# A change to a kernel

A Trainium2 kernel in Tile. Each change is traced through the code before it is run; then its result is given, and at the end why.

## The inputs

From the reference program:

~~~python
D_MODEL = 1024
BATCH = 1
SEQ = 256
DEPTH = 2
CHUNK = 64
HG_HEADS = 4
HG_DK = 128
HG_W = HG_HEADS * HG_DK
RET_HEADS = 4
RET_DK = 128
RET_DV = 256
RET_QK = RET_HEADS * RET_DK
RET_V = RET_HEADS * RET_DV
ML_HEADS = 4
ML_DK = 128
ML_DV = 256
ML_QK = ML_HEADS * ML_DK
ML_V = ML_HEADS * ML_DV
CONV_W = 4
D_FF = 4 * D_MODEL
EPS = 1e-6
GATE_CAP = 15.0
ROPE_BASE = 10000.0
N_EVEN = (DEPTH + 1) // 2
N_ODD = DEPTH // 2
EVEN_IN = 4 * HG_W + 2 * RET_QK + 2 * RET_V
EVEN_OUT = HG_W + RET_V
ODD_IN = 2 * ML_QK + 2 * ML_V + 2 * ML_HEADS
DEPTH_2 = 1
N_HEADS = 8
HEAD_DIM = 128
ATTN_WIDTH = N_HEADS * HEAD_DIM
CONV_WIDTH = 1024
CONV_K = 3
MOBA_BLOCK = 256
MOBA_TOPK = 3
Q_CHUNK = 8
N_BUCKETS = 32
MAX_DISTANCE = 128
IN_WIDTHS = (ATTN_WIDTH, ATTN_WIDTH, ATTN_WIDTH, ATTN_WIDTH,
             CONV_WIDTH, CONV_WIDTH, CONV_WIDTH, CONV_WIDTH,
             D_MODEL, D_MODEL)
IN_COLS = sum(IN_WIDTHS)
IN_OFFSETS = tuple(int(o) for o in np.cumsum(IN_WIDTHS)[:-1])
def setup_inputs(seed=0):
    out = dict(first_inputs(seed))
    for name, value in second_inputs(seed + 1).items():
        if name != "x":
            out[name + "_2"] = value
    return out
def setup_inputs(seed=0):
    import zlib
    import numpy as np
    out = dict(_drawn_inputs(seed))
    spreads = {}
    factors = {'hg_lower_bound': 2.934,
     'od_conv_b': 7.458,
     'norm_g_2': 8.0,
     'rel_bias_2': 64.0,
     'w_o_attn_2': 3.774}
    for name, (base, spread) in spreads.items():
        noise = np.random.default_rng([zlib.crc32(name.encode()), seed]).standard_normal(out[name].shape)
        drawn = base * np.exp(spread * noise) if base else spread * noise
        out[name] = __import__('jax').numpy.asarray(drawn.astype(out[name].dtype))
    for name, factor in factors.items():
        out[name] = (out[name] * factor).astype(out[name].dtype)
    return out
~~~

## The kernel

This version passes the check below. Parts that the changes do not touch are left out, as marked.

~~~python
import math
from contextlib import ExitStack
import numpy as np
import concourse.bass as bass
import concourse.tile as tile
from concourse import mybir
from concourse._compat import with_exitstack
F32 = mybir.dt.float32
F32R = mybir.dt.float32r
U32 = mybir.dt.uint32
AF = mybir.ActivationFunctionType
ALU = mybir.AluOpType
AX = mybir.AxisListType
D = 1024
S = 256
EPS = 1e-6
NEG = -1.0e30
# ... lines 18 to 25 stand in the diff
SPREAD = 4000.0
MARGIN = 400.0
LEAD = 7000.0
LAST = -1.0
TABLES = {AF.Sigmoid: "s", AF.Tanh: "s", AF.Exp: "e", AF.Ln: "l", AF.Sqrt: "q"}
class Job:
    def __init__(self, gen):
        self.gen = gen
        self.wake = 0.0
        self.emitted = False
        self.done = False
class Sched:
    TO_PE, FROM_PE, OTHER = 260.0, 310.0, 160.0
    SAME = {"p": 0.0, "v": 130.0, "a": 40.0, "g": 100.0, "d": 0.0}
    def __init__(self):
        self.E = {"a": 0.0, "v": 0.0, "g": 0.0, "p": 0.0}
# ... lines 42 to 71 left out
    def op(self, e, cost, writes=(), reads=()):
        st = self.E[e]
        if e != "p":
            st = max(st, self.t - 3000.0)
        for ap in reads:
            nm, lo, hi = self.span(ap)
            for l, h, t, w in self.W.get(nm, ()):
                if l < hi and lo < h:
                    st = max(st, t + self.lat(w, e))
        for ap in writes:
            nm, lo, hi = self.span(ap)
            for tab in (self.W, self.R):
                for l, h, t, w in tab.get(nm, ()):
                    if l < hi and lo < h:
                        st = max(st, t + self.lat(w, e))
        f = st + cost
        for ap in writes:
            nm, lo, hi = self.span(ap)
            self.W[nm] = [r for r in self.W.get(nm, ()) if not (lo <= r[0] and r[1] <= hi)] + [(lo, hi, f, e)]
            self.R[nm] = [r for r in self.R.get(nm, ()) if not (lo <= r[0] and r[1] <= hi)]
        for ap in reads:
            nm, lo, hi = self.span(ap)
            self.R[nm] = [r for r in self.R.get(nm, ()) if r[3] != e or not (lo <= r[0] and r[1] <= hi)] \
# ... lines 95 to 100 left out
    def reuse(self, tag, bufs, ap):
        ring = self.ring.setdefault(tag, [])
        ring.append(ap)
        if len(ring) > bufs:
            old = ring.pop(0).tensor.name
            acc = self.W.get(old, []) + self.R.get(old, [])
            self.W[ap.tensor.name] = [(0, 1 << 20, t, w) for l, h, t, w in acc]
    def came(self, ap, t):
        nm, lo, hi = self.span(ap)
        self.W[nm] = self.W.get(nm, []) + [(lo, hi, t, "d")]
    def start(self, gen):
        j = Job(gen)
        self.jobs.append(j)
        if self.cur is None:
            self.step(j)
        return j
    def step(self, j):
        self.cur = j
        self.fin = self.t
        try:
            d = next(j.gen)
            j.emitted = d == LAST
# ... lines 123 to 126 left out
        except StopIteration:
            j.emitted = j.done = True
# ... lines 129 to 135 left out
    def finish(self, j):
        while not j.emitted:
            self.t = max(self.t, min(k.wake for k in self.jobs))
            self.run()
# ... lines 140 to 154 left out
    def w(self, i, T, k0, n):
        return self.p[i][:, T, k0:k0 + n, :]
# ... lines 157 to 178 left out
    def w(self, i, T, k0, n):
        return self.p[k0 // 4][:, T, k0 % 4:k0 % 4 + n, i, :]
# ... lines 181 to 188 left out
def tile_model(ctx: ExitStack, tc: tile.TileContext, I: dict, out: bass.AP, stop=None):
    nc = tc.nc
    sc = Sched()
    cpool = ctx.enter_context(tc.tile_pool(name="const", bufs=1))
# ... lines 193 to 202 left out
    def s4(dt=F32, n=1024):
        return pool.tile([128, n], dt, tag="s4", bufs=10, name=nm("s4_"))
    def s2(dt=F32, n=512):
        return pool.tile([128, n], dt, tag="s2", bufs=8, name=nm("s2_"))
    def small(n=8):
        return pool.tile([128, 16], F32, tag="sm", bufs=24, name=nm("sm_"))
    def mmb():
        t = psum.tile([128, 512], F32, tag="mm", bufs=4, name=nm("mm_"))
        sc.reuse("mm", 4, t)
        return t
    def axb():
        t = psum.tile([128, 512], F32, tag="ax", bufs=4, name=nm("ax_"))
        sc.reuse("ax", 4, t)
        return t
# ... lines 217 to 223 left out
    def A(o, i, f=AF.Copy, **kw):
        c = fs(i) / 1.2 + 90
        ptr = [kw[k] for k in ("bias", "scale") if isap(kw.get(k))]
        acc = [kw["accum_out"]] if isap(kw.get("accum_out")) else []
        c += 93 * len(ptr) + 93 * len(acc)
        if f in TABLES and TABLES[f] != sc.table:
            sc.table = TABLES[f]
            c += 1283
        sc.op("a", c, [o] + acc, [i] + ptr)
        nc.scalar.activation(o, i, f, **kw)
    def tt(o, a, b, op, e="v"):
        sc.op(e, fs(o) * (1.0417 if e == "v" else 2.1) + 70, [o], [a, b])
        (nc.vector if e == "v" else nc.gpsimd).tensor_tensor(out=o, in0=a, in1=b, op=op)
    def ts(o, a, s1, s2_, op0, op1=None, e="v"):
        ptr = [k for k in (s1, s2_) if isap(k)]
        sc.op(e, fs(o) * (0.55 if e == "v" else 1.1) + 70 + 40 * len(ptr), [o], [a] + ptr)
        kw = {} if op1 is None else {"op1": op1}
        (nc.vector if e == "v" else nc.gpsimd).tensor_scalar(
            out=o, in0=a, scalar1=s1, scalar2=s2_, op0=op0, **kw)
    def stt(o, a, s, b, op0, op1, **kw):
        sc.op("v", fs(o) * 1.0417 + 70 + (60 if isap(s) else 0), [o], [a, b] + ([s] if isap(s) else []))
        nc.vector.scalar_tensor_tensor(out=o, in0=a, scalar=s, in1=b, op0=op0, op1=op1, **kw)
    def rec(o, i):
        sc.op("v", fs(i) * 6.3 + 60, [o], [i])
        nc.vector.reciprocal(o, i)
    def cp(o, i):
        sc.op("v", fs(o) * 1.0417 + 70, [o], [i])
        nc.vector.tensor_copy(o, i)
# ... lines 252 to 254 left out
    def mm(o, l, r, start, stop_, c):
        sc.op("p", c, [o], [l, r])
        nc.tensor.matmul(o, l, r, start=start, stop=stop_)
    def tr(o, i, idt, c=109.0):
        sc.op("p", c, [o], [i, idt])
        nc.tensor.transpose(o, i, idt)
    def raw(ap, off, dims):
        return bass.AP(tensor=ap.tensor, offset=ap.offset + off, ap=[list(ap.ap[0])] + [list(d) for d in dims])
    def bc(ap2, n):
        return ap2[:, None, :].to_broadcast([ap2.shape[0], n, ap2.shape[1]])
    def load(o, i, q=None):
        sc.came(o, max(sc.E["p"], 0.0) + 4000.0)
        (q or nc.sync).dma_start(o, i)
    x = cpool.tile([128, 2, D], F32, name="x")
    ident = cpool.tile([128, 128], F32, name="ident")
    epst = cpool.tile([128, 1], F32, name="epst")
    ones = cpool.tile([128, 128], F32R, name="ones")
    vec_in = pool.tile([84, 128], F32, tag="s2", bufs=8, name="vec_in")
    vec = cpool.tile([128, 84], F32, name="vec")
    lbv = cpool.tile([128, 8], F32, name="lbv")
    silc = cpool.tile([128, 8], F32, name="silc")
    ghg = cpool.tile([128, 128], F32, name="ghg")
    gret = cpool.tile([128, 256], F32, name="gret")
# ... lines 278 to 285 stand in the diff
    def gain(ap, q=None):
        t = s4()
# ... lines 288 to 294 stand in the diff
    def unit(ap):
        units.append(ap)
        return len(units) - 1
    def U(uid, fn, cost):
# ... lines 299 to 305 stand in the diff
    order = []
    def emit_load():
# ... lines 308 to 313 stand in the diff
        else:
            load(t, src)
        raws[k] = t
        free = st["done"][k - RB] if k >= RB else 0.0
        st["dma"] = max(st["dma"], free + 2000.0) + 1480.0
        st["arrive"].append(st["dma"])
        sc.W[t.tensor.name] = [(0, 1024, st["dma"], "d")]
        st["load"] += 1
    def emit_split():
        k = st["split"]
        kind, val = order[k]
        t = raws.pop(k)
        if kind == "w":
            u = pool.tile([128, 2, 1024], F32R, tag="u", bufs=NU, name=nm("u_"))
# ... lines 328 to 335 stand in the diff
            val[1](t)
# ... lines 337 to 343 stand in the diff
                continue
            if k >= len(order):
                return
            if order[k][0] == "w" and st["live"] >= NU:
                return
            if order[k][0] == "w" and due[order[k][1]] - st["at"] > LEAD:
                if st["arrive"][k] > sc.t + 300 or sc.E["a"] > sc.t + 800 or \
                        sc.E["v"] > sc.t + 500:
                    return
            elif st["arrive"][k] > sc.t + 1500:
                return
            emit_split()
    sc.pump = pump
    def need(uid):
        while uid not in tiles:
            if st["load"] <= st["split"]:
                emit_load()
            emit_split()
    def run_prog():
        last = {}
        for i, s_ in enumerate(prog):
            if s_[0] == "u":
                last[s_[1]] = i
        at = 0.0
        for k, uid, fn, c in prog:
            if k == "u":
                due.setdefault(uid, at)
            at += c
        for i, (k, uid, fn, c) in enumerate(prog):
            if k == "f":
                fn()
            else:
                need(uid)
                fn(tiles[uid])
                if last[uid] == i:
                    del tiles[uid]
                    st["live"] -= 1
                    st["free"].append(sc.t)
                st["at"] += c
            pump()
    def mmA(ps, act, T, kt, u, off, start, stop_):
        hi, lo = act.l(0, T, kt), act.l(1, T, kt)
        mm(ps, hi, u[:, 0, off:off + 512], start, False, 227.4)
        mm(ps, hi, u[:, 1, off:off + 512], False, False, 227.4)
        mm(ps, lo, u[:, 0, off:off + 512], False, stop_, 227.4)
    def mmB(ps, act, kt, u, off, start, stop_):
        wh, wl = u[:, 0, off:off + 128], u[:, 1, off:off + 128]
        mm(ps, wh, act.r(0, kt), start, False, 119.9)
        mm(ps, wh, act.r(1, kt), False, False, 119.9)
        mm(ps, wl, act.r(0, kt), False, stop_, 119.9)
    def units1(w, c0, k0=0, nk=8):
        return [unit(w[(k0 + 2 * j) * 128:(k0 + 2 * j + 2) * 128, c0:c0 + 512]
                     .rearrange("(a p) c -> p a c", p=128)) for j in range(nk // 2)]
    def units2(w, k0, nk):
        return [unit(w[(k0 + j) * 128:(k0 + j + 1) * 128, 0:1024]) for j in range(nk)]
    def blockA(w, c0, act, evac, alloc=None):
        us = units1(w, c0)
        ps = {}
        def fn(j):
            def g(u):
                for T in range(2):
                    if j == 0:
                        ps[T] = (alloc or mmb)()
                    for a in range(2):
                        mmA(ps[T], act(), T, 2 * j + a, u, a * 512, j == 0 and a == 0, j == 3 and a == 1)
            return g
        for j in range(4):
            U(us[j], fn(j), 2729.0)
        F(lambda: evac(ps))
    def stagA(wcs, act, evac, before=None):
        us = [units1(w, c) for w, c in wcs]
        for T in range(2):
            if before is not None:
                F(lambda T=T: before(T))
            for b in range(2):
                ps = {}
                def fn(j, T=T, b=b, ps=ps):
                    def g(u):
                        if j == 0:
                            ps[0] = mmb()
                        for a in range(2):
                            mmA(ps[0], act(), T, 2 * j + a, u, a * 512, j == 0 and a == 0, j == 3 and a == 1)
                    return g
                for j in range(4):
                    U(us[b][j], fn(j), 1364.0)
                F(lambda T=T, b=b, ps=ps: evac(T, b, ps[0]))
    def blockB(w, c0, act, evac, alloc=None, nk=8):
        us = units1(w, c0, 0, nk)
        ps = []
        def fn(j):
            def g(u):
                if j == 0:
                    ps.extend([(alloc or mmb)(), (alloc or mmb)()])
                for a in range(2):
                    for c in range(4):
                        mmB(ps[c // 2][:, (c % 2) * 256:(c % 2) * 256 + 256], act(), 2 * j + a, u,
                            a * 512 + c * 128, j == 0 and a == 0 and c % 2 == 0, j == nk // 2 - 1 and a == 1 and c % 2 == 1)
            return g
        for j in range(nk // 2):
            U(us[j], fn(j), 2878.0)
        F(lambda: evac(ps))
# ... lines 445 to 451 left out
    def blockB2(w, c0, act, evac):
        us = units1(w, c0)
        ps, vs, jobs = {}, [], []
        def fn(c, j):
            def g(u):
                if j == 0:
                    ps[c] = axb()
                for a in range(2):
                    mmB2(ps[c], act(), 2 * j + a, u, a * 512 + c * 128, j == 0 and a == 0, j == 3 and a == 1)
            return g
# ... lines 462 to 484 left out
    def junk():
        return pool.tile([128, 512], F32, tag="junk", bufs=1, name=nm("junk_"))
    class Stat:
        def __init__(self):
            self.ss = small()
        def first(self, ap):
            A(junk(), ap, AF.Square, accum_out=self.ss[:, 0:1])
            A(self.ss[:, 2:3], self.ss[:, 0:1], AF.Identity, bias=epst, scale=1.0 / D)
        def second(self, ap):
            A(junk(), ap, AF.Square, accum_out=self.ss[:, 1:2])
            A(self.ss[:, 3:4], self.ss[:, 1:2], AF.Sqrt, bias=self.ss[:, 2:3], scale=1.0 / D)
            rec(self.ss[:, 4:5], self.ss[:, 3:4])
            return self.ss[:, 4:5]
    def new_act8():
        return Act(a8(F32R), a8(F32R), "tk", 8)
    def to_act(src, act, T, k0, n):
        pt = axb()
        for j in range(n):
            tr(pt[:, j * 128:(j + 1) * 128], src[:, j * 128:(j + 1) * 128], ident)
        p3 = pt[:, :n * 128].rearrange("p (k c) -> p k c", k=n)
        A(act.w(0, T, k0, n), p3)
        tt(act.w(1, T, k0, n), p3, act.w(0, T, k0, n).bitcast(F32), ALU.subtract)
    def pre(T, g, act, shift=None, wait=0.0):
        if wait:
            yield wait
        s_ = Stat()
        s_.first(x[:, T, 0:512])
        rs = s_.second(x[:, T, 512:1024])
        hb, at = [], []
        for h in range(2):
            c = slice(h * 512, h * 512 + 512)
            hb.append(s2())
            stt(hb[h], x[:, T, c], rs, g[h] if isinstance(g, list) else g[:, c], ALU.mult, ALU.mult)
            if shift is not None:
                tt(hb[h], hb[h], shift[:, c], ALU.add)
            at.append(sc.E["v"])
        for h in range(2):
            yield (at[h],)
            to_act(hb[h], act, T, h * 4, 4)
        yield LAST
    def post(T, st_, yb, g):
        rs = st_.second(yb[1])
        for h in range(2):
            c = slice(h * 512, h * 512 + 512)
            t = s2()
            stt(t, yb[h], rs, g[:, c], ALU.mult, ALU.mult)
            tt(x[:, T, c], x[:, T, c], t, ALU.add)
        yield
    def chain(T, st_, yb, gpost, gpre, act, shift=None):
        yield from post(T, st_, yb, gpost)
        if gpre is not None:
            yield from pre(T, gpre() , act(), shift() if shift else None)
    class Stage:
        def __init__(self):
            self.job = {}
            self.act = None
        def get(self):
            if self.act is None:
                self.act = Pair("tk", [a8(F32R), a8(F32R)])
            return self.act
        def before(self, T):
            sc.finish(self.job[T])
# ... lines 547 to 549 left out
    def out_stag(us, act_of, nxt, gpost, gpre, shift=None, ybanks=None, first=True):
        n = len(us)
        yb = ybanks if ybanks is not None else {}
        for T in range(2):
            st_ = []
            for h, j in row_order(n):
                def g(u, T=T, h=h, j=j):
                    if first and j == 0:
                        yb[T, h] = mmb()
                    act, kt = act_of(j)
                    mmA(yb[T, h], act, T, kt, u, h * 512, first and j == 0, j == n - 1)
                U(us[j], g, 682.0)
                if (h, j) == (0, n - 1):
                    def f0(T=T, st_=st_):
                        st_.append(Stat())
                        st_[0].first(yb[T, 0])
                    F(f0)
            def f1(T=T, st_=st_):
                if shift is not None:
                    sc.finish(MOD["job"])
                nxt.job[T] = sc.start(chain(T, st_[0], (yb[T, 0], yb[T, 1]), gpost(),
                                            gpre, nxt.get, shift))
            F(f1)
    E3 = {}
    def bias_load():
        E3["oh"] = oh = s2()[:, 0:384]
        E3["rb"] = rb = small()[:, 0:8]
        E3["bm"] = bm = s2()[:, 0:384]
        load(oh[0:32, :], I["k_onehot"])
        load(rb[0:32, :], I["rel_bias_2"])
        load(bm[0:8, :], I["k_bmask"])
    def bias_rows():
        oh, rb, bm = E3["oh"], E3["rb"], E3["bm"]
        pb = axb()
        mm(pb[0:8, 0:384], rb[0:32, 0:8], oh[0:32, :], True, True, 640.0)
        tt(bm[0:8, :], pb[0:8, 0:384], bm[0:8, :], ALU.add)
        yield 1000.0
        scr = E3["scr"] = dram.tile([8, 16, 384], F32, name="scr")
        load(scr, bm[0:8, None, :].to_broadcast([8, 16, 384]))
        yield LAST
    w_ev = I["ev_w_in"][0]
# ... lines 591 to 619 stand in the diff
        o = 0
        for ap, n in rows:
            load(vec_in[o:o + n, :], ap.rearrange("a (b p) -> (a b) p", p=128))
            o += n
        E1["masks"] = s4()[:, 0:768].rearrange("p (l c) -> p l c", l=6)
        load(E1["masks"], I["k_masks"])
        load(ghg, I["ev_hg_norm_g"][0].partition_broadcast(128))
        load(gret, I["ev_ret_norm_g"][0].partition_broadcast(128))
        load(gml, I["od_ml_norm_g"][0].partition_broadcast(128))
    F(setup)
    def vec_job():
        pt = axb()
        tr(pt[:, 0:84], vec_in, ident[0:84, 0:84])
        A(vec, pt[:, 0:84])
        e = small(16)
        m = small()
        tt(m[:, 0:4], vec[:, 0:4], vec[:, 4:8], ALU.max)
        tt(m[:, 0:4], m[:, 0:4], vec[:, 8:12], ALU.max)
        tt(e[:, 0:12].rearrange("p (a b) -> p a b", a=3), vec[:, 0:12].rearrange("p (a b) -> p a b", a=3),
           bc(m[:, 0:4], 3), ALU.subtract)
        A(e[:, 0:12], e[:, 0:12], AF.Exp)
        tt(m[:, 0:4], e[:, 0:4], e[:, 4:8], ALU.add)
        tt(m[:, 0:4], m[:, 0:4], e[:, 8:12], ALU.add)
        rec(m[:, 4:8], m[:, 0:4])
        tt(lbv[:, 0:4], e[:, 0:4], m[:, 4:8], ALU.mult)
        ts(lbv[:, 4:8], lbv[:, 0:4], -1.0, 1.0, ALU.mult, ALU.add)
        A(e[:, 0:8], vec[:, 76:84], AF.Sigmoid)
        tt(silc, vec[:, 76:84], e[:, 0:8], ALU.mult)
        yield LAST
    def ev_first(T, b, ps):
        if T == 0:
            E1["vg", b] = s4()
            if b == SMALL:
# ... lines 653 to 670 stand in the diff
            E1["KQ"], E1["QP"] = KQ, QP
# ... lines 672 to 678 stand in the diff
            ts(KQ[:, 0:1024], sf, -1.0, 1.0, ALU.mult, ALU.add)
            yield
            A(QP[:, 1024:2048], sf, AF.Ln)
            yield LAST
        E1["fjob"] = sc.start(job())
    blockB(w_ev, 512, h0.get, ev_f)
    def ev_q(ps):
# ... lines 686 to 693 stand in the diff
        E1["hg"] = sc.start(job())
    def hgrn():
        KQ, QP = E1["KQ"], E1["QP"]
        ST = [s2(), s2()]
        ST01 = s2()
        for T in range(2):
            nc.gpsimd.memset(ST[T], 0.0)
        def masked(l, T, lo, ro):
            sp = axb()
            for h in range(4):
                mm(sp[:, h * 128:h * 128 + 128], lo(h, T), ro(h, T), True, True, 222.0)
            sc.op("v", 600.0, [ST[T]], [sp])
            nc.vector.copy_predicated(ST[T].rearrange("p (h c) -> p h c", h=4), bc(E1["masks"][:, l, :].bitcast(U32), 4),
                                      sp.rearrange("p (h c) -> p h c", h=4))
        def part(t, o):
            return lambda h, T: t[:, o + h * 256 + T * 128:o + h * 256 + T * 128 + 128]
        for T in range(2):
            masked(5, T, part(KQ, 0), part(KQ, 1024))
        yield
        for l in range(8):
            h = 1 << l
            gn = 512 // h
            E = s4()
            if l == 5:
                for g in range(2):
                    ev, ei = raw(E, g * 64, [[128, 8], [32, 2], [1, 32]]), [[128, 8], [64, 2], [1, 32]]
                    A(ev, raw(QP, g * (1024 + h), ei), AF.Exp)
                    tt(ev, ev, raw(KQ, g * (1024 + h), ei), ALU.mult)
            else:
                ev = raw(E, 0, [[h, 2], [2 * h, gn], [1, h]])
                A(ev, raw(QP, 0, [[1024 + h, 2], [2 * h, gn], [1, h]]), AF.Exp)
                tt(ev, ev, raw(KQ, 0, [[1024 + h, 2], [2 * h, gn], [1, h]]), ALU.mult)
# ... lines 726 to 734 left out
            elif l < 7:
                sp = axb()
                for T in range(2):
                    for hh in range(4):
                        o = hh * 256 + T * 128
                        mm(sp[0:64, T * 256 + hh * 64:T * 256 + hh * 64 + 64], E[:, o:o + 64], E[:, o + 64:o + 128],
                           True, True, 116.0)
                for T in range(2):
                    s3 = ST[T].rearrange("p (h c) -> p h c", h=4)
                    p3 = sp[0:64, T * 256:T * 256 + 256].rearrange("p (h c) -> p h c", h=4)
                    if l == 6:
                        cp(s3[0:64, :, 64:128], p3)
                    else:
                        for b in range(2):
                            cp(s3[64 * b:64 * b + 32, :, 64 * b + 32:64 * b + 64],
                               p3[32 * b:32 * b + 32, :, 32 * b:32 * b + 32])
            else:
                sp = axb()
                for hh in range(4):
                    mm(sp[:, hh * 128:hh * 128 + 128], E[:, hh * 256:hh * 256 + 128],
# ... lines 755 to 760 left out
        for T in range(2):
            po = axb()
            for h in range(4):
                c = slice(h * 128, h * 128 + 128)
                if T == 0:
                    mm(po[:, c], ST[0][:, c], E1["v", 0][:, c], True, True, 222.0)
                else:
                    mm(po[:, c], ST01[:, c], E1["v", 0][:, c], True, False, 222.0)
                    mm(po[:, c], ST[1][:, c], E1["v", 1][:, c], False, True, 222.0)
            y = s2()
            s_ = small(16)
            A(y, po, AF.Square)
            y3 = y.rearrange("p (h c) -> p h c", h=4)
            red(s_[:, 0:4], y3, ALU.add)
            A(s_[:, 4:8], s_[:, 0:4], AF.Sqrt, bias=epst, scale=1.0 / 128)
            rec(s_[:, 8:12], s_[:, 4:8])
# ... lines 777 to 780 left out
        yield LAST
    blockB(w_ev, 0, h0.get, ev_q)
    def ret_consts():
        t_ = s2()
        E1["cos"] = t_[:, 0:256]
        E1["sin"] = t_[:, 256:512]
        load(E1["cos"].rearrange("p (t c) -> p t c", t=2), I["k_cos"].rearrange("(t p) c -> p t c", p=128))
        load(E1["sin"].rearrange("p (t c) -> p t c", t=2), I["k_sin"].rearrange("(t p) c -> p t c", p=128))
        E1["decay"] = s4()
        load(E1["decay"].rearrange("p (h t) -> p h t", h=4), I["k_decay"])
    F(ret_consts)
    def rope_evac(key):
        def evac(ps):
# ... lines 794 to 799 stand in the diff
                    a3, b3 = (m.rearrange("p (h c) -> p h c", h=4) for m in (m1, m2))
                    cs, sn = (E1[k][:, T * 128:T * 128 + 128] for k in ("cos", "sin"))
                    tt(a3, p3, bc(cs, 4), ALU.mult)
                    tt(b3[:, :, 0:64], p3[:, :, 64:128], bc(sn[:, 0:64], 4), ALU.mult)
                    tt(b3[:, :, 64:128], p3[:, :, 0:64], bc(sn[:, 64:128], 4), ALU.mult)
                    tt(m1, m1, m2, ALU.add)
                    yield
                    pt = axb()
                    for h in range(4):
                        tr(pt[:, h * 128:h * 128 + 128], m1[:, h * 128:h * 128 + 128], ident)
                    A(dst[:, T * 512:T * 512 + 512], pt)
                yield LAST
            E1[key + "job"] = sc.start(job())
        return evac
    blockA(w_ev, 2048, h0.get, rope_evac("rq"))
    blockA(w_ev, 2560, h0.get, rope_evac("rk"))
    def ret_scores():
        def job():
            q4, k4 = (E1[k].rearrange("p (t h c) -> p t h c", t=2, h=4) for k in ("rq", "rk"))
            S0 = s4()
            S1 = s2()
            dec = E1["decay"].rearrange("p (h t) -> p h t", h=4)
            for i in range(2):
                sp = axb()
                for h in range(2):
                    mm(sp[:, h * 256:h * 256 + 256], k4[:, 0, 2 * i + h, :], q4[:, :, 2 * i + h, :], True, True, 430.0)
                tt(S0[:, i * 512:i * 512 + 512], sp, E1["decay"][:, i * 512:i * 512 + 512], ALU.mult)
            sp = axb()
            for h in range(4):
                mm(sp[:, h * 128:h * 128 + 128], k4[:, 1, h, :], q4[:, 1, h, :], True, True, 222.0)
            tt(S1.rearrange("p (h c) -> p h c", h=4), sp.rearrange("p (h c) -> p h c", h=4), dec[:, :, 0:128], ALU.mult)
            E1["S0"], E1["S1"] = S0, S1
            yield LAST
        sc.finish(E1["rqjob"])
        sc.finish(E1["rkjob"])
        E1["sjob"] = sc.start(job())
    def ret_v(b):
        def evac(ps):
            for T in range(2):
# ... lines 839 to 845 stand in the diff
        return evac
    blockA(w_ev, 3072, h0.get, ret_v(0))
    blockA(w_ev, 3584, h0.get, ret_v(1))
    def ret_out(b):
        def job():
            S0, S1 = E1["S0"], E1["S1"]
            for T in range(2):
                po = axb()
                for i in range(2):
                    h = 2 * b + i
                    c = slice(i * 256, i * 256 + 256)
                    if T == 0:
                        mm(po[:, c], S0[:, h * 256:h * 256 + 128], E1["rv", 0, b][:, c], True, True, 430.0)
                    else:
                        mm(po[:, c], S0[:, h * 256 + 128:h * 256 + 256], E1["rv", 0, b][:, c], True, False, 430.0)
                        mm(po[:, c], S1[:, h * 128:h * 128 + 128], E1["rv", 1, b][:, c], False, True, 430.0)
                if b == 0:
                    E1["ot", T] = s4()
                y = E1["ot", T][:, b * 512:b * 512 + 512]
                s_ = small(16)
                for i in range(2):
                    A(junk()[:, 0:256], po[:, i * 256:i * 256 + 256], AF.Square, accum_out=s_[:, i:i + 1])
                A(s_[:, 4:6], s_[:, 0:2], AF.Sqrt, bias=epst, scale=1.0 / 256)
                rec(s_[:, 8:10], s_[:, 4:6])
                for i in range(2):
                    stt(y[:, i * 256:i * 256 + 256], po[:, i * 256:i * 256 + 256], s_[:, 8 + i:9 + i], gret,
                        ALU.mult, ALU.mult)
                E1["o", T, b] = y
                yield
        return job()
    def ret_g(b):
        def evac(ps):
# ... lines 878 to 886 stand in the diff
                    to_act(sg[T], E1["act_r"], T, 4 * b, 4)
                yield LAST
            if b == 0:
                E1["act_r"] = new_act8()
                E1["o1"] = sc.start(ret_out(1))
            sc.finish(E1["o%d" % b])
            E1["rg", b] = sc.start(job())
        return evac
    def start_o0():
        sc.finish(E1["sjob"])
        E1["o0"] = sc.start(ret_out(0))
    F(start_o0)
    blockA(w_ev, 4096, h0.get, ret_g(0))
    blockA(w_ev, 4608, h0.get, ret_g(1))
    def gains(keys):
        def f():
            for k in keys:
                G[k] = gain(ng[k[1], k[2]] if k[0] == "g" else I[k[0]])
        return f
    F(gains([("g", 0, 1), ("g", 0, 2)]))
    w_o = I["ev_w_out"][0]
# ... lines 908 to 910 left out
    F(lambda: sc.finish(E1["hg"]))
    for T in range(2):
        for j in range(4):
            def g_(u, T=T, j=j):
                for h in range(2):
                    if j == 0:
                        yb0[T, h] = mmb()
                    mmA(yb0[T, h], E1["act_h"], T, j, u, h * 512, j == 0, False)
            U(us_h[j], g_, 1364.0)
    F(lambda: (sc.finish(E1["rg", 0]), sc.finish(E1["rg", 1])))
    m0 = Stage()
    out_stag(us_r, lambda j: (E1["act_r"], j), m0, lambda: G["g", 0, 1], lambda: G["g", 0, 2], ybanks=yb0, first=False)
    marks["s3"] = (len(prog), m0)
    def mlp(l, stage, nxt, gpost, gpre, shift=None, ada=None):
        w1, w2 = I["mlp_w1"][l], I["mlp_w2"][l]
# ... lines 926 to 930 left out
        def evac_a(T, b, ps):
            def job():
                if T == 0:
                    Z[b] = z_tile(b)
                r, s_ = s2(), s2()
# ... lines 936 to 938 left out
                pt = axb()
                for j in range(4):
                    tr(pt[:, j * 128:j * 128 + 128], s_[:, j * 128:j * 128 + 128], ident)
                p3 = pt.rearrange("p (k c) -> p k c", k=4)
                hi, lo = (Z[b].p[i][:, :, T * 128:T * 128 + 128] for i in range(2))
                A(hi, p3)
                tt(lo, p3, hi.bitcast(F32), ALU.subtract)
                yield LAST
            zj[b, T] = sc.start(job())
        def evac_b(b):
            def evac(ps):
                def job():
                    Z[b] = z_tile(b)
                    for i in range(2):
                        s_ = s2()
                        if ada is None:
                            stt(s_, ps[i], 0.0, ps[i], ALU.max, ALU.mult)
                        else:
                            A(s_, ps[i], AF.Relu)
                            A(s_, s_, AF.Square)
                        hi, lo = (Z[b].p[k][:, 2 * i:2 * i + 2, :].rearrange("p k c -> p (k c)") for k in range(2))
                        A(hi, s_)
                        tt(lo, s_, hi.bitcast(F32), ALU.subtract)
                    yield LAST
                zj[b, 0] = zj[b, 1] = sc.start(job())
            return evac
        yb = {}
        def w2_block(b):
            us = units2(w2, 4 * b, 4)
            F(lambda: (sc.finish(zj[b, 0]), sc.finish(zj[b, 1])))
            for j in range(4):
                def g(u, j=j):
                    for T in range(2):
                        for h in range(2):
                            if b == 0 and j == 0:
                                yb[T, h] = mmb()
                            mmA(yb[T, h], Z[b], T, j, u, h * 512, b == 0 and j == 0, False)
                U(us[j], g, 2729.0)
        stagA([(w1, 0), (w1, 512)], stage.get, evac_a, stage.before)
        for b in range(2, 8):
            blockB2(w1, b * 512, stage.get, evac_b(b))
            if b == 3:
                F(gains([k for k in (gpost, gpre) if k is not None]))
            if l == 0 and b == 4:
                F(bias_load)
            if l == 0 and b == 5:
                F(lambda: sc.start(bias_rows()))
            w2_block(b - 2)
        us = units2(w2, 24, 8)
# ... lines 988 to 1019 left out
    def od_gates():
# ... lines 1021 to 1026 left out
        def job():
            rows = [s2() for _ in range(4)]
# ... lines 1029 to 1093 left out
    def od_og(T, b, ps):
        def job():
            sg = s2()
# ... lines 1097 to 1111 left out
    def od_qk(key, o, scale):
        def evac(ps):
            def job(i):
# ... lines 1115 to 1117 left out
                for c in range(2):
                    kc = o + 2 * i + c
                    A(part(y, c), part(ps[i], c), AF.Identity, scale=vec[:, 12 + 24 + kc:13 + 24 + kc],
                      bias=vec[:, 44 + kc:45 + kc])
# ... lines 1122 to 1142 left out
        for T in range(2):
# ... lines 1144 to 1180 left out
        s_, r_ = small(), small()
# ... lines 1182 to 1208 left out
        for T in range(2):
# ... lines 1210 to 1215 left out
                def g(u, T=T, h=h, j=j):
                    if j == 0:
                        yb[T, h] = mmb()
                    mmA(yb[T, h], E2["act"], T, j, u, h * 512, j == 0, j == 7)
# ... lines 1220 to 1250 left out
    def mod_job():
# ... lines 1252 to 1255 left out
        def split(n):
# ... lines 1257 to 1321 left out
    def attn(b, prev, ps):
# ... lines 1323 to 1330 left out
        for hh in range(4):
# ... lines 1332 to 1349 left out
            pt = axb()
# ... lines 1351 to 1371 left out
    def conv_half(b):
# ... lines 1373 to 1377 left out
        def cx(ps):
            def job():
# ... lines 1380 to 1402 left out
        def cg(ps):
            def job():
# ... lines 1405 to 1436 left out
    def wo_conv(T, b, ps):
        def job():
# ... lines 1439 to 1486 left out
    for T in range(2):
# ... lines 1488 to 1495 left out
        def ff(T=T):
# ... lines 1497 to 1507 left out
    first = []
    for s_ in prog:
# ... lines 1510 to 1536 left out
def _constants():
# ... lines 1538 to 1541 left out
    cos, sin = np.cos(ang).astype(f4), np.sin(ang).astype(f4)
    i = np.arange(128)
    s_, t_ = i[:, None], i[None, :]
# ... lines 1545 to 1591 left out
~~~

## The check

Each version is built for the chip and then run in the instruction-level simulator with its race detector on. The run must end, and the outputs must be finite and agree with the reference within bounds. A version can fail by a data race, a semaphore race, a deadlock, NaN or inf, wrong values, a read of memory that it has not written, or a refusal by the build. The simulator fills memory that was never written with NaN and refuses most reads of bytes that still belong to an earlier tile. Tile gives a tile its slot at its first write; tiles of one tag take their slots in the order in which the code first writes them, while other ready work may be reordered; a deadlock over slots is found when the kernel is built. The race detector takes semaphore waits and drains, with what follows from them, as order. Queue order serves between TensorE's matmuls and transposes, except in the row-tile case below; on another engine it does not order a compute instruction's write after an earlier compute instruction's read, whatever the distance. It also counts as data races, when nothing orders them, two engines on one PSUM bank and 32-partition quadrant, reads included; two matmuls from different row tiles of one tiling mode into one bank and quadrant; and two Pool instructions in which different Q7 cores both read or both write the same 16 partitions, the cores being counted from each operand's start partition. A wait on an engine's compute instruction covers its earlier compute instructions. Most reads of SBUF or PSUM bytes last written under another tensor's name are refused, padding included.

## Change 1, to the kernel above

~~~diff
--- before.py
+++ after.py
@@ -18,8 +18,8 @@
 NU = 8
 RB = 5
 TAIL = 2
-WARM = 9
-AFTER = 1
+WARM = 10
+AFTER = 3
 FIRST = 5
 SMALL = 1
 WAIT1 = 6000.0
@@ -278,8 +278,12 @@
     gml = cpool.tile([128, 256], F32, name="gml")
     xr = I["x"][0].rearrange("(t p) d -> p t d", p=128)
     ng = I["norm_g"]
-    g_row = s4()[0:1, :]
-    load(g_row, ng[0:1, 0, :])
+    load(ident, I["k_ident"], nc.scalar)
+    g8 = s2()[0:8, 0:128]
+    load(g8, ng[0, 0, :].rearrange("(k p) -> k p", p=128))
+    gcol = cpool.tile([128, 8], F32, name="gcol")
+    rsx = cpool.tile([128, 2], F32, name="rsx")
+    rrow = cpool.tile([128, 256], F32, name="rrow")
     for h in range(2):
         load(x[:, 0, h * 512:(h + 1) * 512], xr[:, 0, h * 512:(h + 1) * 512])
     nc.vector.memset(epst, EPS)
@@ -288,7 +292,6 @@
         load(t, ap.partition_broadcast(128), q)
         return t
     G = {}
-    load(ident, I["k_ident"])
     units = []
     prog = []
     marks = {}
@@ -299,7 +302,7 @@
         prog.append(("u", uid, fn, cost))
     def F(fn):
         prog.append(("f", None, fn, 0.0))
-    st = dict(at=0.0, load=0, split=0, live=0, nu=0, free=[], arrive=[], done=[], dma=6000.0)
+    st = dict(at=0.0, load=0, split=0, live=0, nu=0, free=[], arrive=[], done=[], dma=4420.0, hold=True)
     raws = {}
     due = {}
     tiles = {}
@@ -308,6 +311,8 @@
         k = st["load"]
         kind, val = order[k]
         t = pool.tile([128, 1024], F32, tag="raw", bufs=RB, name=nm("raw_"))
+        if k == 1:
+            nc.vector.memset(t[0:1, 0:1], 0.0)
         src = units[val] if kind == "w" else val[0]
         if len(src.shape) == 3:
             load(t.rearrange("p (a c) -> p a c", a=src.shape[1]), src)
@@ -328,8 +333,9 @@
             if len(st["free"]) >= st["nu"] - NU + 1 > 0:
                 sc.W[u.tensor.name] = [(0, 2048, st["free"][st["nu"] - NU], "p")]
             st["nu"] += 1
-            A(u[:, 0, :], t)
-            tt(u[:, 1, :], t, u[:, 0, :].bitcast(F32), ALU.subtract)
+            for c in ([slice(0, 512), slice(512, 1024)] if k == 0 else [slice(0, 1024)]):
+                A(u[:, 0, c], t[:, c])
+                tt(u[:, 1, c], t[:, c], u[:, 0, c].bitcast(F32), ALU.subtract)
             tiles[val] = u
             st["live"] += 1
         else:
@@ -337,7 +343,7 @@
         st["done"].append(max(sc.E["v"], sc.E["a"] + 1300.0))
         st["split"] += 1
     def pump():
-        while True:
+        while not st["hold"]:
             k = st["split"]
             if st["load"] < len(order) and st["load"] < k + RB:
                 emit_load()
@@ -591,29 +597,79 @@
     h0 = Stage()
     E1 = {}
     def setup():
-        g_z = [s4(F32R), s4(F32R)]
-        for t in g_z:
-            nc.gpsimd.memset(t.bitcast(F32), 0.0)
         nc.vector.memset(ones.bitcast(F32), 1.0)
         A(small()[:, 0:1], epst, AF.Sqrt)
+        warm = axb()
+        def warming(n):
+            for _ in range(n):
+                nc.tensor.matmul(warm.rearrange("p (a c) -> p a c", a=4), ones, bc(ones, 4), start=True, stop=True)
+        warming(WARM - AFTER)
+        sc.t = 4000.0
+        gp = axb()
+        tr(gp[:, 0:8], g8, ident[0:8, 0:8], 64.0)
+        cp(gcol, gp[:, 0:8])
+        for k in range(FIRST):
+            emit_load()
+            if k == 1:
+                load(x[:, 1, :], xr[:, 1, :])
+                st["dma"] += 1700.0
+        gain_only(0)
+        warming(AFTER)
+        sc.t = max(sc.t, 7000.0)
+    def gain_only(T):
+        act = h0.get()
         for h in range(2):
-            c = slice(h * 512, h * 512 + 512)
-            A(g_z[0][0:1, c], g_row[:, c])
-            tt(g_z[1][0:1, c], g_row[:, c], g_z[0][0:1, c].bitcast(F32), ALU.subtract)
-        warm = axb()
-        for i in range(WARM):
-            nc.tensor.matmul(warm.rearrange("p (a c) -> p a c", a=4), ones, bc(ones, 4), start=True, stop=True)
-            if i == WARM - AFTER - 1:
-                G["g", 0, 0] = [axb(), axb()]
-                for h in range(2):
-                    for k in range(2):
-                        nc.tensor.matmul(G["g", 0, 0][h], ones, g_z[k][:, h * 512:h * 512 + 512], start=k == 0, stop=k == 1)
-        sc.t = 1200.0 + WARM * 427.0 + 1700.0
-        for _ in range(FIRST):
-            emit_load()
-        load(x[:, 1, :], xr[:, 1, :])
+            pt = axb()
+            for j in range(4):
+                k = 4 * h + j
+                tr(pt[:, j * 128:j * 128 + 128], x[:, T, k * 128:k * 128 + 128], ident)
+            for j in range(4):
+                k = 4 * h + j
+                p3 = pt[:, j * 128:j * 128 + 128].rearrange("p (a c) -> p a c", a=1)
+                A(act.w(0, T, k, 1), p3, AF.Copy, scale=gcol[:, k:k + 1])
+                stt(act.w(1, T, k, 1), p3, gcol[:, k:k + 1], act.w(0, T, k, 1).bitcast(F32), ALU.mult, ALU.subtract)
+    def factor(T):
+        yield 1400.0 + 2800.0 * T
+        s_ = Stat()
+        s_.first(x[:, T, 0:512])
+        yield
+        A(junk(), x[:, T, 512:1024], AF.Square, accum_out=s_.ss[:, 1:2])
+        A(s_.ss[:, 3:4], s_.ss[:, 1:2], AF.Sqrt, bias=s_.ss[:, 2:3], scale=1.0 / D)
+        rec(rsx[:, T:T + 1], s_.ss[:, 3:4])
+        yield LAST
+    def factor_rows():
+        dg = s2()
         for T in range(2):
-            h0.job[T] = sc.start(pre(T, G["g", 0, 0], h0.get(), wait=WAIT1 * T))
+            ts(dg[:, T * 128:T * 128 + 128], ident, rsx[:, T:T + 1], None, ALU.mult)
+        yield
+        pt = axb()
+        mm(pt[:, 0:256], ones.bitcast(F32), dg[:, 0:256], True, True, 430.0)
+        cp(rrow, pt[:, 0:256])
+        yield LAST
+    def first_block():
+        us = units1(w_ev, 1024)
+        ps = {}
+        def fn(j, T):
+            def g(u):
+                if j == 0:
+                    ps[T] = mmb()
+                for a in range(2):
+                    mmA(ps[T], h0.get(), T, 2 * j + a, u, a * 512, j == 0 and a == 0, j == 3 and a == 1)
+                if (j, T) == (1, 0):
+                    gain_only(1)
+                    st["hold"] = False
+                    for t in range(2):
+                        E1["fac", t] = sc.start(factor(t))
+            return g
+        for j, T in ((0, 0), (1, 0), (0, 1), (1, 1), (2, 0), (2, 1), (3, 0), (3, 1)):
+            U(us[j], fn(j, T), 1364.0)
+        def ev():
+            for T in range(2):
+                sc.finish(E1["fac", T])
+            for T in range(2):
+                ev_first(T, 0, ps[T])
+            E1["rows"] = sc.start(factor_rows())
+        F(ev)
     def small_loads():
         rows = [(I["hg_lower_bound"], 12), (I["od_conv_w"][0], 32), (I["od_conv_b"], 8),
                 (I["conv_w_2"][0], 24), (I["c_2"], 8)]
@@ -653,18 +709,22 @@
                 small_loads()
         if b == 0:
             v = E1["vg", 0][:, T * 512:T * 512 + 512]
-            A(v, ps)
+            A(v, ps, AF.Copy, scale=rsx[:, T:T + 1])
             E1["v", T] = v
         else:
             s_ = E1["vg", 1][:, T * 512:T * 512 + 512]
-            A(s_, ps, AF.Sigmoid)
-            tt(s_, ps, s_, ALU.mult)
+            A(s_, ps, AF.Sigmoid, scale=rsx[:, T:T + 1])
+            stt(s_, ps, rsx[:, T:T + 1], s_, ALU.mult, ALU.mult)
             tt(s_.rearrange("p (h c) -> p h c", h=4), s_.rearrange("p (h c) -> p h c", h=4), bc(ghg, 4),
                ALU.mult)
             E1["g", T] = s_
         if T == 1 and b == 0:
             sc.start(vec_job())
-    stagA([(w_ev, 1024), (w_ev, 1536)], h0.get, ev_first, h0.before)
+    first_block()
+    blockA(w_ev, 1536, h0.get, lambda ps: [ev_first(T, 1, ps[T]) for T in range(2)])
+    F(lambda: sc.finish(E1["rows"]))
+    def scaled(o, ps):
+        tt(o.rearrange("p (a c) -> p a c", a=2), ps.rearrange("p (a c) -> p a c", a=2), bc(rrow, 2), ALU.mult)
     def ev_f(ps):
         def job():
             KQ, QP = a8(), a8()
@@ -672,7 +732,9 @@
             sf = s4()
             nc.gpsimd.memset(QP[:, 0:1024], 0.0)
             for i in range(2):
-                A(sf[:, i * 512:i * 512 + 512], ps[i], AF.Sigmoid)
+                c = slice(i * 512, i * 512 + 512)
+                scaled(sf[:, c], ps[i])
+                A(sf[:, c], sf[:, c], AF.Sigmoid)
             for h in range(4):
                 c = slice(h * 256, h * 256 + 256)
                 ts(sf[:, c], sf[:, c], lbv[:, 4 + h:5 + h], lbv[:, h:h + 1], ALU.mult, ALU.add)
@@ -686,8 +748,10 @@
         def job():
             s_ = s4()
             for i in range(2):
-                A(s_[:, i * 512:i * 512 + 512], ps[i], AF.Sigmoid)
-                tt(E1["KQ"][:, 1024 + i * 512:1536 + i * 512], ps[i], s_[:, i * 512:i * 512 + 512], ALU.mult)
+                c, z = slice(i * 512, i * 512 + 512), E1["KQ"][:, 1024 + i * 512:1536 + i * 512]
+                scaled(z, ps[i])
+                A(s_[:, c], z, AF.Sigmoid)
+                tt(z, z, s_[:, c], ALU.mult)
             yield
             yield from hgrn()
         sc.finish(E1["fjob"])
@@ -794,6 +858,11 @@
             def job():
                 dst = s4()
                 E1[key] = dst
+                if key == "rq":
+                    for T in range(2):
+                        for k in ("cos", "sin"):
+                            c = E1[k][:, T * 128:T * 128 + 128]
+                            ts(c, c, rsx[:, T:T + 1], None, ALU.mult)
                 for T in range(2):
                     p3 = ps[T].rearrange("p (h c) -> p h c", h=4)
                     m1, m2 = s2(), s2()
@@ -839,7 +908,7 @@
                 if b == 0:
                     E1["rvt", T] = s4()
                 v = E1["rvt", T][:, b * 512:b * 512 + 512]
-                A(v, ps[T])
+                A(v, ps[T], AF.Copy, scale=rsx[:, T:T + 1])
                 E1["rv", T, b] = v
             if b == 0:
                 ret_scores()
@@ -878,9 +947,9 @@
             def job():
                 sg = [s2(), s2()]
                 for T in range(2):
-                    A(sg[T], ps[T], AF.Sigmoid)
+                    A(sg[T], ps[T], AF.Sigmoid, scale=rsx[:, T:T + 1])
                 for T in range(2):
-                    tt(sg[T], ps[T], sg[T], ALU.mult)
+                    stt(sg[T], ps[T], rsx[:, T:T + 1], sg[T], ALU.mult, ALU.mult)
                 for T in range(2):
                     tt(sg[T], sg[T], E1["o", T, b], ALU.mult)
                     yield
~~~

### Trace

1. Inventory of the hunks.
   - Constants: `WARM` 10 and `AFTER` 3. `SMALL = 1` is an unchanged context line.
   - Prologue: `g_row` goes. New are `g8` (tag s2), `gcol` [128,8], `rsx` [128,2] and `rrow` [128,256]. `ident` is now loaded from the scalar queue.
   - `st` gains `hold=True`, and `pump` loops only while hold is false.
   - `emit_load`: a one-element memset on raw tile k = 1. `emit_split`: k = 0 is split in two halves.
   - `setup`: the gain matmuls go. Added are `gp`, `gain_only(0)`, two warming groups (tag ax), and the load of `x[:, 1, :]` between raw loads.
   - New `gain_only`, `factor`, `factor_rows` and `first_block` (tags ax, mm, sm, junk, s2).
   - `stagA` for columns 1024 and 1536 becomes `first_block()` followed by `blockA(w_ev, 1536, ...)`.
   - The evacuations apply `rsx` per partition, or `rrow` along the free axis. The rope tables are scaled by `rsx`.

2. Algebra. The old activation is x·rs·g. The new one is x·g, and rs is a factor per token that can leave the matmul. In blockA outputs the tokens are partitions, so `rsx[:, T:T + 1]` is the right factor. In blockB outputs the free axis is 2 channel groups × 256 tokens. `ones.T @ diag(rsx)` puts rs of each token in every partition, and `bc(rrow, 2)` repeats it over the two groups. The values agree.

3. Gain column. `g8` is [8,128] with row k holding g[128k..128k+127]. `tr(gp[:, 0:8], g8, ident[0:8, 0:8])` gives gcol[p,k] = g[128k+p]. For h = 0, j = 0, k = 0; for h = 1, j = 3, k = 7. The transposed chunk k has channels 128k+p on its partitions, so `gcol[:, k:k+1]` matches. Both `g8` and `ident` are loaded before the transpose. This closes.

4. Do the ACT and DVE reads of one `pt` bank in `gain_only` collide? `A(act.w(0,...), p3, ...)` for j+1 and the `stt` for j read the same bank on two engines, and the Trainium skill page on PSUM counts read with read as a collision. Tile, however, serializes any pair of two engines on one bank within a tensor. `stt` for j also reads the hi part that `A` for j wrote. It has one PSUM tensor input and a [128,1] scalar in SBUF, which is legal for VectorE.

5. Slots of tag ax (4). The first writes are warm, gp, pt(h=0), pt(h=1): four tiles, four slots. `warming(AFTER)` writes warm again before the fifth tile, which is first written in `gain_only(1)`. By then every warm access has been issued, and nothing behind the fifth tile is needed to release warm. No cycle arises.

6. Slots of tag mm (4). `first_block` takes ps[0] at (0,0) and ps[1] at (0,1). The groups have separate banks, with start only at j = 0, a = 0. Trips: (0,0), (1,0), (0,1), (1,1), and so on to (3,1). The T = 1 activations are written by `gain_only(1)` inside (1,0), before (0,1). Unit 0 stays in `tiles` until its last use at (0,1). With hold true, `need` still calls `emit_split` by itself. `hold` goes false in (1,0). No stall is visible.

7. Raw tile k = 1: the memset writes one element, and the load then overwrites the tile. It is a tracked write after write on one tile. The split halves of k = 0 cover 0:512 and 512:1024 of both parts, so `u` is complete.

8. Is `rsx` written before its reads? `ev` calls `sc.finish(E1["fac", T])` for both T. `factor` reaches `yield LAST` only after `rec(rsx[:, T:T + 1], ...)`. `ev_first` and `factor_rows` come after that. The later `F(lambda: sc.finish(E1["rows"]))` precedes `ev_f`, so `rrow` is also ready. These reads are covered.

9. The order of `ev_first` calls has changed, so its side effects need following. It contains:
   `if T == 0: E1["vg", b] = s4()`, then `if b == SMALL: small_loads()`, and near its end `if T == 1 and b == 0: sc.start(vec_job())`.
   The old `stagA` order was, for T in 0,1 and b in 0,1: (0,0), (0,1), (1,0), (1,1). `small_loads` ran at (T=0, b=1), the second call, and `vec_job` started at (1,0), the third. The loads came first.

10. The new order. `ev` in `first_block` runs `ev_first(0, 0, ps[0])` and then `ev_first(1, 0, ps[1])`. In the first call b = 0 is not `SMALL` = 1, so nothing is loaded. In the second, T = 1 and b = 0, so `vec_job` starts. `small_loads` runs only at (T=0, b=1), in the evacuation of `blockA(w_ev, 1536, ...)`, after four more units.

11. Could `vec_job` be held back until then? `start` has `if self.cur is None: self.step(j)`, and `step` does `next(j.gen)` at once. `ev` is called from `run_prog`, not inside a job. `vec_job` has no yield before its end, so its first instruction, `tr(pt[:, 0:84], vec_in, ident[0:84, 0:84])`, is issued right there. The lines that reset `cur` are left out, but jobs started from such `F` functions rely on that path.

12. Who writes `vec_in` before this? It is declared with `pool.tile([84, 128], ...)`, and its only printed writes are `load(vec_in[o:o + n, :], ...)` inside `small_loads`. `setup` does not touch it. The transpose reads a tile that has never had a write and so has no slot. A later load cannot serve an earlier read in code order, because Tile derives dependences from traced order. If bytes came through, they would be NaN from unwritten memory, flowing into `vec`, `lbv` and `silc`.

13. Remaining places. `ghg` is read only when b = 1, after `small_loads` in the T = 0 call, so it is fine. The cos/sin scaling happens once, under key "rq". Both rq and rk then use the scaled tables, each needing one factor rs per token. That is correct provided the rq job runs before the rk job, as their start order gives. `dg` uses columns 0:256, both halves written. `E1["masks"]` is loaded in `small_loads` before `hgrn`.

14. Weighing. The slots, banks and scale factors close. The read of `vec_in` ahead of its only loads is in traced order and does not depend on timing. The forecast is a failure by a read of memory never written, met at the `vec_job` transpose. NaN downstream or a builder complaint would be other faces of the same fault.

Verdict before the run: it reads memory that it has not written, or goes out of bounds (chance of passing: 4 in 100).

### Result

The version produced NaN or inf.

~~~text
NonfiniteError: ax_39_277 has 10752 nan elements, 100%
~~~

## Trying a fix

Step 12 found this fault: the 10752 elements of ax_39_277 equal 128 × 84, the size of `pt[:, 0:84]`, which `vec_job` transposes from the unloaded `vec_in`. A repair must put `small_loads` before `vec_job`; `SMALL = 0` does so in the first `ev_first` call.

~~~diff
--- before.py
+++ after.py
@@ -22,5 +22,5 @@
 AFTER = 3
 FIRST = 5
-SMALL = 1
+SMALL = 0
 WAIT1 = 6000.0
 SPREAD = 4000.0
~~~

With `SMALL = 0`, `ev_first(0, 0, ps[0])` issues all five loads of `vec_in`, 84 rows in all, before `ev_first(1, 0, ps[1])` starts `vec_job`, so Tile makes the transpose wait for them. `E1["masks"]` now takes its s4 slot before both vg tiles; the same three tiles stay live, so the count does not grow. The remaining risk is a second fault that the NaN hid in the rescaled evacuations or in left-out lines. Chance of passing: 85 in 100.

The patched version passed the check.

The run confirms the cause and shows that no second fault that the check finds lay behind the NaN; it was not run on a chip. The patch cures the fault by issuing the loads of `vec_in` before the read. It gives up the distance between them: four units stood between loads and job before the change, and now both come in one `ev`. No other printed place needs mending for this fault.

## Why change 1 failed

The rule is Tile's: it takes dependences from the order in which the code issues accesses, so a load issued later cannot feed an earlier read.

Before the change, `stagA` ran both b of T = 0 ahead of T = 1. The loads keyed to (0,1) therefore preceded the job keyed to (1,0), and that nesting alone protected the read.

A chip would be harmed too: the transpose would take whatever the slot held, and `lbv` and `silc` would be built from it.

The trace in hindsight. The cause was right. The outcome named was not quite: step 14's "a failure by a read of memory never written" was reported as NaN, which steps 12 and 14 mention only as a secondary face. Steps 9 to 12 decided it; the evacuation orders recount correctly.

Step 12's "and so has no slot" did not stop the build: the kernel built and ran, so the read had an address. Its "flowing into `vec`, `lbv` and `silc`" is what the code implies; the message names only the `ax` tile.

Step 11 rested on the left-out lines that reset `cur`; the result fits an immediate start.

To carry over. When a change reorders calls, as by splitting a loop nest or reversing it, list the new call order and check every side effect keyed to a particular call, above all a load and the job that reads its tile.
